# A change to a kernel

A Trainium2 kernel in Tile. Each change is traced through the code before it is run; then its result is given, and at the end why.

## The inputs

From the reference program:

~~~python
D_MODEL = 1024
BATCH = 1
SEQ = 512
DEPTH = 2
GRID_W = 64
CTX_LEN = 256
N_EVEN = (DEPTH + 1) // 2
N_ODD = DEPTH // 2
N_MOD = 6
POOL_WINDOWS = (2, 4, 8, 16)
POOL_GROUPS = len(POOL_WINDOWS)
D_POOL = D_MODEL // 2
POOL_GW = D_POOL // POOL_GROUPS
D_CONV = D_MODEL // 2
CONV_W = 31
AB_IN = D_POOL + 2 * D_CONV
AB_MIX = D_POOL + D_CONV
MLSTM_HEADS = 4
MLSTM_DH = D_MODEL // 8
D_MLSTM = MLSTM_HEADS * MLSTM_DH
MLSTM_CHUNK = 128
N_GATE = 4 * MLSTM_HEADS
ATT_QH = 8
ATT_KVH = 2
ATT_DH = D_MODEL // 16
ATT_GROUP = ATT_QH // ATT_KVH
ATT_BLOCK = 128
ROPE_THETA = 10000.0
ROPE_F = ATT_DH // 4
CD_SPLITS = (D_MLSTM, D_MLSTM, D_MLSTM, D_MLSTM, N_GATE, ATT_QH * ATT_DH, ATT_KVH * ATT_DH, ATT_KVH * ATT_DH)
CD_IN = sum(CD_SPLITS)
CD_CUTS = tuple(sum(CD_SPLITS[:i + 1]) for i in range(len(CD_SPLITS) - 1))
CD_MIX = D_MLSTM + ATT_QH * ATT_DH
PEER_HEADS = 8
PEER_NKEYS = 128
PEER_N = PEER_NKEYS * PEER_NKEYS
PEER_TOPK = 16
PEER_DKEY = 256
PEER_BLOCK = 128
~~~

The reference program's inputs, by name, type and shape:

~~~text
x: float32 [1, 512, 1024]
c: float32 [1, 1024]
ctx: float32 [1, 256, 1024]
c_ctx: float32 [1024]
mod_w: float32 [2, 1024, 6144]
mod_b: float32 [2, 6144]
ln_g: float32 [2, 2, 1024]
ln_b: float32 [2, 2, 1024]
ab_w_in: float32 [1, 1024, 1536]
pool_w: float32 [1, 4, 128, 128]
pool_ls: float32 [1, 512]
conv_w: float32 [1, 31, 512]
conv_b: float32 [1, 512]
conv_ln_g: float32 [1, 512]
conv_ln_b: float32 [1, 512]
ab_w_out: float32 [1, 1024, 1024]
cd_w_in: float32 [1, 1024, 2832]
mlstm_gate_b: float32 [1, 4, 4]
mlstm_norm_g: float32 [1, 512]
q_norm_g: float32 [1, 64]
k_norm_g: float32 [1, 64]
cd_w_out: float32 [1, 1024, 1024]
peer_w_q: float32 [2, 1024, 2048]
peer_keys: float32 [2, 2, 128, 128]
peer_u: float32 [2, 16384, 1024]
peer_v: float32 [2, 16384, 1024]
~~~

## The kernel

This version passes the check below. Parts that the changes do not touch are left out, as marked.

~~~python
import math
from contextlib import ExitStack, contextmanager, nullcontext
import numpy as np
import concourse.bass as bass
import concourse.tile as tile
from concourse import mybir
F32 = mybir.dt.float32
F32R = mybir.dt.float32r
BF16 = mybir.dt.bfloat16
I32 = mybir.dt.int32
U32 = mybir.dt.uint32
AF = mybir.ActivationFunctionType
OP = mybir.AluOpType
AX = mybir.AxisListType
P = 128
D = 1024
KB = D // P
NLAT, NCTX = 4, 2
NTOK = (NLAT + NCTX) * P
# ... lines 20 to 22 left out
HEADS = 8
TOPK = 16
NCHUNK = 128
GRP = 4
GG = 8
V_ORDER = (("w_lo", "w", "v_raw", "w_hi", "v_hi", "v_lo"), ("w", "v_hi", "v_raw", "w_hi", "w_lo", "v_lo"))
TG = 16
# ... lines 30 to 36 left out
RB = (4, 5)
AQ = 0
LG = (1, 0)
LAGS = (3, 4, 5, 6)
PA = (6, 12)
TM = (5, 5)
QL = (2, 2)
LM = (2, 4, 6, 8, 10, 12)
MQ = 1
XB = 3
MO = 1
# ... lines 48 to 53 stand in the diff
CONV_W = 31
ROPE_F = 16
class Tracked:
    def __init__(self, engine):
        self.engine, self.last = engine, None
    def matmul(self, *args, **kw):
        self.last = self.engine.matmul(*args, **kw)
        return self.last
    def transpose(self, *args, **kw):
        self.last = self.engine.transpose(*args, **kw)
        return self.last
def kernel_body(tc, a, out):
    nc = tc.nc
    V, S, G, PE, SP = nc.vector, nc.scalar, nc.gpsimd, Tracked(nc.tensor), nc.sync
# ... lines 68 to 76 stand in the diff
    def bcast(ap, n):
        return bass.AP(tensor=ap.tensor, offset=ap.offset, ap=[[0, P], [1, n]])
    kp = pool(ctx, "consts")
    dr = pool(ctx, "scratch", 1, DRAM)
    NL = NLAT * P
    def kt(shape, name, dt=F32):
        return kp.tile(shape, dt, name=name)
    small = kt([P, a["smalls"].shape[1]], "small")
    SP.dma_start(small, a["smalls"])
    off = [0]
    def part(*shape):
        n = int(np.prod(shape))
# ... lines 89 to 97 left out
    iota, row = kt([P, P], "iota"), kt([P, 1], "row")
    G.iota(iota, pattern=[[1, P]], base=0, channel_multiplier=0, allow_small_or_imprecise_dtypes=True)
    G.iota(row, pattern=[[1, 1]], base=0, channel_multiplier=1, allow_small_or_imprecise_dtypes=True)
    ident = kt([P, P], "ident")
    V.tensor_scalar(ident, iota, row, None, op0=OP.is_equal)
    iota16 = kt([P, TOPK], "iota16", BF16)
# ... lines 104 to 106 left out
    class Operand:
        class Cols:
            def __init__(self, parts):
                self.parts = parts
            def __getitem__(self, at):
                p, k, sl = at
                for c0, part in reversed(self.parts):
                    if sl.start >= c0:
                        return part[p, k, sl.start - c0:sl.stop - c0]
        def __init__(self, n, name, cut=None):
            self.stack = ExitStack()
            self.pool = p = pool(self.stack, name, side="right")
            self.bounds = [(0, n)] if cut is None else [(0, cut), (cut, n)]
            self.hi, self.lo = ([(c0, p.tile([P, KB, c1 - c0], F32R, name=f"{name}{z}{c0}")) for c0, c1 in self.bounds]
                                for z in "hl")
            self.hi, self.lo = (v[0][1] if cut is None else self.Cols(v) for v in (self.hi, self.lo))
            self.name = name
        def fill(self, b, src):
            for c0, c1 in self.bounds:
                split(self.hi[:, b, c0:c1], self.lo[:, b, c0:c1], src[:, c0:c1])
        def freed(self):
# ... lines 128 to 133 stand in the diff
    anchor, loaded, copied = [None], [None], [None]
    scT = kt([P, KB, 2], "scT")
    S.activation(scT, cT, AF.Silu)
    modT = [kt([P, 48, 2], f"modT{l}") for l in range(2)]
    mrow = [kt([P, P], f"mrow{i}") for i in range(2)]
    mcount = [0]
    for r in mrow:
        G.memset(r, 0.0)
    def mod_piece(l, j, w, pp, tag="small", bufs=2, after=None, queue=SP):
        nb = KB // len(w)
        ps = pp.tile([P, P], F32, name="modp", tag=tag, bufs=bufs)
        for k in range(KB):
            if k % nb == 0:
# ... lines 147 to 152 left out
        row = mrow[mcount[0] % 2]
        pt = pp.tile([P, P], F32, name="modt", tag=tag, bufs=bufs)
# ... lines 155 to 158 left out
        pt = pt.rearrange("p (g r) -> p g r", r=32)[:, :, :2]
# ... lines 160 to 163 left out
    def gate_rows(dst, l, blk, s, wp, pp, tag="small", bufs=2):
        for h in range(2):
            ps = pp.tile([P, 512], F32, name="gps", tag=tag, bufs=bufs)
            for b in range(4):
                dg = wp.tile([P, P], F32, name="gdiag", bufs=2)
                V.tensor_scalar(dg, ident, modT[l][:, blk + 4 * h + b, s:s + 1], None, op0=OP.mult)
                PE.matmul(ps[:, b * P:(b + 1) * P], ones, dg, start=True, stop=True)
            S.copy(dst[:, h * 512:(h + 1) * 512], ps)
    def rstd_of(r, var, eps, wp, shape, tag, bufs=2):
# ... lines 173 to 177 left out
        V.tensor_tensor(q, r, r, op=OP.mult)
        V.tensor_tensor(q, q, s, op=OP.mult)
        V.tensor_scalar(q, q, -0.5, 1.5, op0=OP.mult, op1=OP.add)
        V.tensor_tensor(r, r, q, op=OP.mult)
    def like(v, shape_of):
        return v if len(shape_of.shape) == len(v.shape) else v.rearrange("p (b n) -> p b n", n=P)
    def resid_norm(y, xsrc, gb, wp, bufs=2, tp=None, tmp=None, xb=2, cut=1):
        tp = tp or wp
        xt = tp.tile([P, D], F32, name="rl_x", bufs=xb)
        SP.dma_start(xt, xsrc)
        tmp = wp.tile([P, D], F32, name="rl_tmp", tag="rl_tmp", bufs=bufs) if tmp is None else tmp
# ... lines 189 to 202 left out
    def resid_ln(y, xsrc, dst, gb, lg, lb, wp, xo=None, bufs=2, tp=None, xb=2, cut=1):
        xt, tmp, mean, r = resid_norm(y, xsrc, gb, wp, bufs, tp, None, xb, cut)
        halves = [slice(h * D // cut, (h + 1) * D // cut) for h in range(cut)]
        for sl in halves:
            V.scalar_tensor_tensor(tmp[:, sl], tmp[:, sl], mean, lg[:, sl], op0=OP.subtract, op1=OP.mult)
        xo = xt if xo is None else xo
        for h, sl in enumerate(halves):
            V.scalar_tensor_tensor(xo[:, sl], tmp[:, sl], r, lb[:, sl], op0=OP.mult, op1=OP.add)
            (S if h else SP).dma_start(dst[:, sl], xo[:, sl])
    def normed(y, xsrc, gb, wp, bufs=2, tp=None, tmp=None, xb=2, cut=1):
        xt, tmp, mean, r = resid_norm(y, xsrc, gb, wp, bufs, tp, tmp, xb, cut)
        nb = wp.tile([P, 1], F32, name="rl_nb", bufs=2)
# ... lines 215 to 225 left out
    def affine(xn, dst, lg, lb, queue=SP):
        V.tensor_tensor(xn, xn, lg, op=OP.mult)
        V.tensor_tensor(xn, xn, lb, op=OP.add)
# ... lines 229 to 237 left out
    def split(hi, lo, src):
        copied[0] = S.copy(hi, src)
        return V.tensor_tensor(lo, src, hi.bitcast(F32), op=OP.subtract)
# ... lines 241 to 247 left out
    def chunk_parts(wp, bufs=2, tag="c"):
        return [wp.tile([P, KB, P], F32R, name=f"c_{z}", tag=f"{tag}_{z}", bufs=bufs) for z in ("hi", "lo")]
    def load_chunk(src, wp, bufs=2, tag="c", rbufs=3, parts=()):
        raw = wp.tile([P, KB, P], F32, name="c_raw", tag=tag + "_raw", bufs=rbufs)
        loaded[0] = SP.dma_start(raw, src)
        wh, wl = parts.pop() if parts else chunk_parts(wp, bufs, tag)
        anchor[0] = split(wh, wl, raw)
        return wh, wl
    def turn(hf, ps, xt, t, scale, shift, all_act=False, b0=0):
        s = 0 if t < NLAT else 1
        n = ps.shape[1]
        for i in range(n):
            b = b0 + i
            PE.transpose(ps[:, i], xt[:, b] if len(xt.shape) == 3 else xt[:, b * P:(b + 1) * P], ident)
        for i in range(n):
            b = b0 + i
            m, c = scale[:, b, s:s + 1], shift[:, b, s:s + 1]
            if i < n // 2 and not all_act:
                V.tensor_scalar(hf[:, b], ps[:, i], m, c, op0=OP.mult, op1=OP.add)
            else:
                S.activation(hf[:, b], ps[:, i], AF.Identity, bias=c, scale=m)
# ... lines 269 to 286 stand in the diff
        for s, g in enumerate(gb):
            gate_rows(g, l, 16, s, wp, pp, *small)
        lg = wp.tile([P, D], F32, name="lg")
        lb = wp.tile([P, D], F32, name="lb")
# ... lines 291 to 299 stand in the diff
            if hf is not None:
                parts_of(op, t, hf)
            affine(xn, x_d[2 * l][t], lg, lb, G)
        for t in ORDER[l]:
            yield t
# ... lines 305 to 320 stand in the diff
                    finish(*held)
            held = t, xn, None, None
        t, xn = held[:2]
# ... lines 324 to 335 stand in the diff
        wl = wp.tile([P, KB, D], F32R, name="wol")
        for k in range(KB):
            raw = rp.tile([P, D], F32, name="wo_raw", tag=tag, bufs=2)
            SP.dma_start(raw, src[k * P:(k + 1) * P])
            split(wh[:, k], wl[:, k], raw)
# ... lines 341 to 347 stand in the diff
    def mixer0(gt):
        with ExitStack() as es:
            xp = pool(es, "m0x")
            ec = ExitStack()
            cp = pool(ec, "m0c")
            e3 = ExitStack()
            ppS = pool(e3, "m0psS", 1, PSUM)
            ppB = pool(e3, "m0psB", 1, PSUM)
            e4 = ExitStack()
            wp = pool(e4, "m0w")
            ea = ExitStack()
            mw = pool(ea, "m0mod", side="right")
# ... lines 360 to 367 left out
            for k in range(KB):
                xt = wp.tile([P, NTOK], F32, name="xt", bufs=4)
# ... lines 370 to 376 left out
            def zchunk(m):
                wh, wl = load_chunk(a["ab_w_in"][m], wp, 2, "c", 2)
# ... lines 379 to 516 left out
            for g in range(4):
                sq = wp.tile([P, NTOK], F32, name="csq", bufs=2)
                for c0, o, ln in segs:
                    V.tensor_tensor(cacc[:, g, c0:c0 + ln], cacc[:, g, c0:c0 + ln], rs[:, o:o + ln], op=OP.mult)
                    S.activation(sq[:, o:o + ln], cacc[:, g, c0:c0 + ln], AF.Silu, bias=conv_lb[:, g:g + 1],
                                 scale=conv_g[:, g:g + 1])
                op.fill(4 + g, sq)
            e5.close()
            e3.close()
            xsrc = a["x_tok"].rearrange("(t p) d -> t p d", p=P)
            wp = pool(es, "po")
            pp = pool(es, "po_ps", 1, PSUM)
            def wops():
# ... lines 530 to 536 stand in the diff
    def cd_weights(wp, w0, n):
        raw = wp.tile([P, KB, 272], F32, name="t_raw", bufs=2)
        SP.dma_start(raw[:, :, :n], a["cd_w_tok"].rearrange("(b p) n -> p b n", p=P)[:, :, w0:w0 + n])
        wh = wp.tile([P, KB, 272], F32R, name="t_hi", bufs=2)
        wl = wp.tile([P, KB, 272], F32R, name="t_lo", bufs=2)
        split(wh[:, :, :n], wl[:, :, :n], raw[:, :, :n])
        return wh, wl
    def peer(op, l, gt, xdst):
        dense, gath = DENSE[l], GATH[l]
        nd, ng = len(dense), len(gath)
        n = nd * P
        ntg = n // TG
        KEPT = NCHUNK - KEEP[l]
        A_d = dr.tile([NCHUNK // GRP, P, GRP, n], F32, name=f"A_d{l}")
        G_d = dr.tile([P, ntg, P, TG], F32, name=f"G_d{l}")
        ps_, evg = ExitStack(), ExitStack()
        gp = pool(ps_, "gth")
        gate = [gp.tile([P, P], F32, name=f"g_gate{i}") for i in range(ng)]
        idx = [gp.tile([P, P], I32, name=f"g_idx{i}") for i in range(ng)]
        act = gp.tile([P, P], F32, name="g_act")
        pgt = [gp.tile([P, D], F32, name=f"pg{s}") for s in range(2 if l == 0 else 1)]
        def gather(i):
            acc, h = gt["acc"][:, i], gt["h"][:, i]
            for tab in range(2):
                for s in range(P):
                    row = gp.tile([P, D], F32, name="g_row", bufs=6)
                    G.indirect_dma_start(out=row, out_offset=None, in_=a[f"peer_{'uv'[tab]}{l}"],
                                         in_offset=bass.IndirectOffsetOnAxis(ap=idx[i][:, s:s + 1], axis=0))
                    w = act[:, s:s + 1]
                    if tab == 0:
                        V.scalar_tensor_tensor(row, row, 1.0, h, op0=OP.mult, op1=OP.mult, accum_out=w)
                    elif s == 0:
                        V.tensor_scalar(acc, row, w, None, op0=OP.mult)
                    else:
                        V.scalar_tensor_tensor(acc, row, w, acc, op0=OP.mult, op1=OP.add)
                    yield
                if tab == 0:
                    S.activation(act, act, AF.Gelu)
                    V.tensor_tensor(act, act, gate[i], op=OP.mult)
        def gathers():
            for i in range(ng):
                yield from gather(i)
        gq = gathers()
        state = {"g": 0}
# ... lines 581 to 590 left out
            qts = [cw.tile([P, 512], F32, name="qT", tag="at", bufs=2)]
            keys = wp.tile([P, 2, P], F32, name="keys")
            SP.dma_start(keys, a["keysT"][l])
            sv = wp.tile([P, nd + ng, 16, TOPK], F32, name="sv")
            sib = wp.tile([P, nd + ng, 16, TOPK], BF16, name="sib")
            def scores(m, ps, tiles):
                nt = len(tiles)
                qT = qts.pop() if qts else cw.tile([P, 512], F32, name="qT", tag="at", bufs=2)
                S.copy(qT[:, :nt * P], ps)
                ps2 = pp.tile([P, 4, P], F32, name="scps", tag="misc", bufs=4)
                si = wp.tile([P, 4, TOPK], U32, name="si", bufs=2)
                for i in range(nt):
                    PE.matmul(ps2[:, i], qT[:, i * P:(i + 1) * P], keys[:, m % 2], start=True, stop=True)
                for i, t in enumerate(tiles):
                    src = ps2[:, i]
                    s2 = wp.tile([P, P], F32, name="s2", bufs=2)
                    V.max(sv[:, t, m, 0:8], src)
                    V.max_index(si[:, i, 0:8], sv[:, t, m, 0:8], src)
                    V.match_replace(s2, sv[:, t, m, 0:8], src, NEG)
                    V.max(sv[:, t, m, 8:16], s2)
                    V.max_index(si[:, i, 8:16], sv[:, t, m, 8:16], s2)
                V.tensor_copy(sib[:, tiles[0]:tiles[0] + nt, m], si[:, :nt])
# ... lines 613 to 674 left out
                pt = pp.tile([P, 3, P], F32, name="ijps", tag="misc", bufs=4)
                for i in range(3):
                    PE.transpose(pt[:, i], fl[:, i], ident)
                tr = wp.tile([P, 3, P], F32, name="ijT", bufs=2)
# ... lines 679 to 685 left out
                    stg = wp.tile([P, P, TG], F32, name="stage", bufs=2)
                    for b in range(TG // W8):
                        n0 = g * TG + b * W8
                        o1 = wp.tile([P, W8, P], F32, name="o1", bufs=2)
                        o2 = wp.tile([P, W8, P], F32, name="o2", bufs=2)
# ... lines 691 to 697 left out
                        pg = pp.tile([P, W8, P], F32, name="gps", tag="misc", bufs=4)
# ... lines 699 to 728 left out
                    vp["gg"].append(vp["pool"].tile([P, ntg, GG, TG], F32, name="gg", bufs=2))
# ... lines 730 to 784 left out
                ps = pp.tile([P, 512], F32, name="ups", bufs=3)
# ... lines 786 to 790 left out
                at = cw.tile([P, 512], F32, name="at", bufs=2)
# ... lines 792 to 797 left out
                ps = pp.tile([P, 512], F32, name="ups", bufs=3)
# ... lines 799 to 817 left out
                ps = pp.tile([P, 512], F32, name="ups", bufs=3)
# ... lines 819 to 842 left out
        g0 = state["g"]
        with ExitStack() as es:
# ... lines 845 to 847 left out
            lg = lp.tile([P, D], F32, name="lg")
            lb = lp.tile([P, D], F32, name="lb")
# ... lines 850 to 875 left out
                           (nd - 1, 1): lambda: turned_tile(gath[0], 0, gt["acc"][:, 0], plain),
                           (nd - 1, 3): lambda: turned_tile(gath[1], 1, gt["acc"][:, 1], plain)}
# ... lines 878 to 895 left out
            with ExitStack() as e2:
# ... lines 897 to 902 left out
                for turn_, c in enumerate([*first, *range(0, KEPT, GRP)]):
# ... lines 904 to 911 left out
                        tl = {z: wp.tile([P, *sz], dt, name=z, bufs=b) for z, sz, dt, b in kinds if z != "v_raw" or i % 2 == 0}
# ... lines 913 to 927 left out
                    def mm(t, i, halves=(0, 1)):
                        vh, vl, wh, wl = ops[i]
                        sl = slice(t * P, (t + 1) * P)
                        for j, (s, m) in enumerate(((wh, vh), (wh, vl), (wl, vh))):
                            for h in halves:
                                PE.matmul(res[t][:, h * 512:(h + 1) * 512], s[:, sl], m[:, h * 512:(h + 1) * 512],
                                          start=done + i == 0 and j == 0, stop=done + i == NCHUNK - 1 and j == 2)
# ... lines 935 to 943 left out
                    else:
                        last(mm)
            evg.close()
            nxt = None
            if l == 0:
                pre = ExitStack()
                wp = pool(pre, "m1w", side="right")
                with behind_norm():
                    ready = [cd_weights(wp, *CD_FIRST[i]) for i in range(2)]
                nxt = Operand(NTOK, "opb"), pre, wp, ready
                for t, hf in turned:
                    low = parts_of(nxt[0], t, hf)
                with tc.issue_after(low.ins):
                    for f in state["store"]:
# ... lines 958 to 963 stand in the diff
        order = ((4, 5, 0, 1, 2, 3), (5, 4, 3, 2, 1, 0))
        with ExitStack() as es:
            ap = pool(es, "m1a")
            em = ExitStack()
            am = pool(em, "m1m")
            ks = am.tile([P, 6, 512], F32, name="ks")
            vx = am.tile([P, 6, H4, P + 1], F32, name="vx")
            so = [gt["h" if t > 1 else "acc"][:, 0, t % 2 * 512:t % 2 * 512 + 512] for t in range(NLAT)]
            gkv = ap.tile([P, 6, 272], F32, name="gkv")
            qT = am.tile([P, H4, NL], F32, name="mqT")
            aq = ap.tile([P, 8, NL], F32R, name="aq")
# ... lines 975 to 983 left out
            sh = [P, 6, H4]
# ... lines 985 to 987 left out
            with ExitStack() as e2:
                pr = pool(e2, "m1p")
                pp = pool(e2, "m1_ps", 1, PSUM)
# ... lines 991 to 1166 left out
                for m in range(H4):
                    wh, wl = load_chunk(a["cd_w_q"][m], wp, 2, "t", 2)
                    ps = pp.tile([P, NL], F32, name="qps", tag="tps", bufs=5)
                    mm_chunk(ps, wh, wl, op.hi, op.lo, NL)
                    S.copy(qT[:, m], ps)
                    if m % 2:
                        mod()
                for q_ in later + gates:
                    for _ in q_:
                        pass
                later.clear()
                group("v", 0, 512, 256)
                mod()
                group("v", 256, 768, 256)
                group("o", 0, 1024, 256)
# ... lines 1182 to 1188 stand in the diff
                SM = [wp.tile([P, NLAT, 2, 2, P], F32, name=f"sm{d}") for d in range(2)]
                pp = pool(e2, "m1b_ps", 1, PSUM)
                e4 = ExitStack()
                pm = pool(e4, "m1b_pm", 1, PSUM)
                mix = wa.tile([P, NLAT, D], F32, name="mix")
                hs = wp.tile([P, NLAT, 512], F32, name="hs")
                ng = wp.tile([P, 512], F32, name="normg")
                SP.dma_start(ng, bcast(a["norm_g"], 512))
                C = [[wp.tile([P, H4, P + 1], F32, name=f"C{d}{z}") for z in range(2)] for d in range(2)]
                seen = set()
                def wide(name):
                    return pp.tile([P, D], F32, name=name, tag="asps", bufs=2)
# ... lines 1201 to 1302 left out
                        live[t, kv] = (pp.tile([P, 4, DH], F32, name="po", bufs=1),
                                       wa.tile([P, 4, 1], F32, name="asum", bufs=2))
# ... lines 1305 to 1324 left out
                def att_sum(i):
                    t, kv, j = flat[i]
                    pT = live.pop(i)
                    po, sm = live[t, kv]
                    for k in range(6):
                        PE.matmul(po[:, j], pT[:, k], gkv[:, k, 144 + kv * DH:144 + (kv + 1) * DH], start=k == 0, stop=k == 5)
                    if j == 3:
                        V.reciprocal(sm, sm)
                        c0 = 512 + 4 * kv * DH
                        V.tensor_tensor(mix[:, t, c0:c0 + 4 * DH].rearrange("p (h d) -> p h d", d=DH),
                                        po, sm.to_broadcast([P, 4, DH]), op=OP.mult)
                def mix_T(t, half):
                    sl = slice(t * P, (t + 1) * P)
                    ps = state["quad"](4)
# ... lines 1339 to 1345 stand in the diff
                    for i in range(n + 2):
                        if i < n:
                            att_scores(i)
                            yield
                        if 1 <= i <= n:
                            att_turn(i - 1)
                            yield
                        if i >= 2:
                            att_sum(i - 2)
                            yield
                            if i % 8 == 1:
                                yield from mixed(flat[i - 2][0])
# ... lines 1358 to 1367 left out
                halves = []
# ... lines 1369 to 1381 left out
                def fill(n=1):
                    for _ in range(n):
                        step(todo)
# ... lines 1385 to 1389 left out
                while step(mk) != "end":
                    fill()
                rounds = 0
                while scans:
                    for gen in list(scans):
                        if step(gen) == "end":
                            scans.remove(gen)
                        rounds += 1
                        fill(UB[rounds % len(UB)])
                state["scans"] = 0
                em.close()
                e4.close()
                wo = pool(es, "m1wo")
# ... lines 1403 to 1409 stand in the diff
                def wops():
                    return pj.tile([P, D], F32, name="wops", bufs=1) if busy else wide("wops")
# ... lines 1412 to 1418 stand in the diff
                    mix_T(t, 0)
                    ready.add(t)
                    fill(2)
                while busy:
                    busy = step(todo) != "end"
                    count += 1
                    for _ in range(PW[1 + count % (len(PW) - 1)]):
                        if need is None or need in ready:
                            need = step(proj)
                for _ in proj:
                    pass
        return op
    with ExitStack() as es:
        gt = gather_state(0, es)
        op = mixer0(gt)
        nxt = peer(op, 0, gt, x_d[1])
# ... lines 1435 to 1441 stand in the diff
    return np.ascontiguousarray(w.reshape(KB, P, m // P, P).transpose(2, 1, 0, 3))
def host(inp):
    f = {k: np.asarray(v) for k, v in inp.items()}
    x = np.concatenate([f["x"][0], f["ctx"][0]], 0)
    o = {"x_tok": np.ascontiguousarray(x),
         "xT": np.ascontiguousarray(x.T.reshape(KB, P, NTOK).transpose(1, 0, 2))}
    cc = np.stack([f["c"][0], f["c_ctx"]], -1)
    def cols(v):
        return v.reshape(-1, P).T
    sm = [cc.reshape(KB, P, 2).transpose(1, 0, 2).reshape(P, -1),
          f["mod_b"].reshape(2, 48, P).transpose(2, 0, 1).reshape(P, -1),
          cols(f["pool_ls"][0]),
          f["conv_w"][0].reshape(CONV_W, 4, P).transpose(2, 1, 0).reshape(P, -1),
# ... lines 1455 to 1457 left out
    o["smalls"] = np.ascontiguousarray(np.concatenate(sm, 1))
    o["mod_w"] = np.ascontiguousarray(f["mod_w"].reshape(2, KB, P, 12, 512).transpose(0, 3, 2, 1, 4))
    o["ln_g"], o["ln_b"] = f["ln_g"], f["ln_b"]
    o["ab_w_in"] = chunks(f["ab_w_in"][0])
    o["pool_w"] = np.ascontiguousarray(f["pool_w"][0].transpose(1, 0, 2))
    pinv = np.ones((4, 776), np.float32)
    for g in range(4):
        h = 1 << g
        for o0, n in ((0, 512), (520, 256)):
            t = np.arange(n)
            pinv[g, o0:o0 + n] = np.float32(1) / (np.clip(t + h, 0, n) - np.clip(t - h, 0, n)).astype(np.float32)
    o["pinv"] = pinv
# ... lines 1470 to 1478 stand in the diff
        [w[:, 512:2048], w[:, 2064:2576], w[:, 2048:2064], w[:, 2576:]], 1))
    o["gate_b"] = np.ascontiguousarray(f["mlstm_gate_b"][0].reshape(16))
    o["norm_g"], o["qn_g"], o["kn_g"] = f["mlstm_norm_g"][0], f["q_norm_g"][0], f["k_norm_g"][0]
    o["cd_w_out"] = f["cd_w_out"][0]
    t = np.arange(NLAT * P)
    fr = (np.float32(10000.0) ** (-np.arange(ROPE_F, dtype=np.float32) / np.float32(ROPE_F))).astype(np.float32)
    ang = [(v.astype(np.float32)[:, None] * fr).astype(np.float32) for v in (t // 64, t % 64)]
    cos = np.concatenate([np.cos(g) for g in ang for _ in range(2)], 1)
    sin = np.concatenate([z * np.sin(g) for g in ang for z in (-1, 1)], 1)
    o["rope"] = np.stack([cos, sin]).astype(np.float32)
# ... lines 1489 to 1501 left out
~~~

## The check

Each version is built for the chip and then run in the instruction-level simulator with its race detector on. The run must end, and the outputs must be finite and agree with the reference within bounds. A version can fail by a data race, a semaphore race, a deadlock, NaN or inf, wrong values, a read of memory that it has not written, or a refusal by the build. The simulator fills memory that was never written with NaN and refuses most reads of bytes that still belong to an earlier tile. Tile gives a tile its slot at its first write; tiles of one tag take their slots in the order in which the code first writes them, while other ready work may be reordered; a deadlock over slots is found when the kernel is built. The race detector takes semaphore waits and drains, with what follows from them, as order. Queue order serves between TensorE's matmuls and transposes, except in the row-tile case below; on another engine it does not order a compute instruction's write after an earlier compute instruction's read, whatever the distance. It also counts as data races, when nothing orders them, two engines on one PSUM bank and 32-partition quadrant, reads included; two matmuls from different row tiles of one tiling mode into one bank and quadrant; and two Pool instructions in which different Q7 cores both read or both write the same 16 partitions, the cores being counted from each operand's start partition. A wait on an engine's compute instruction covers its earlier compute instructions. Most reads of SBUF or PSUM bytes last written under another tensor's name are refused, padding included.

## Change 1, to the kernel above

~~~diff
--- before.py
+++ after.py
@@ -48,6 +48,10 @@
 PW = (0, 1)
 KEEP = (8, 8)
 GD = (100, 100)
+ROWS = 6
+LAG_G = 2
+RING = 15
+FRONT_SHARE = 1.2
 COST = {"build": (1.03, .73, .85), "gather": (1.15, 1.46, 0), "cand": (1.14, 0, 0), "top": (1.0, 0, 0), "top2": (.67, 0, 0),
         "eq": (1.2, 0, 0), "tree": (.8, 0, 0), "gates": (1.0, 0, .6), "none": (0, 0, 0)}
 NEG = -3.0e38
@@ -68,9 +72,9 @@
     ctx = ExitStack()
     PSUM = bass.MemoryType.PSUM
     DRAM = bass.MemoryType.DRAM
-    DENSE = ([0, 1, 2, 3], [0, 1, 2])
-    GATH = ([4, 5], [3])
-    ORDER = ([4, 5, 0, 1, 2, 3], [3, 0, 1, 2])
+    DENSE = ([0, 1, 2, 3], [0, 1])
+    GATH = ([4, 5], [3, 2])
+    ORDER = ([4, 5, 0, 1, 2, 3], [3, 2, 0, 1])
     def pool(stack, name, bufs=1, space=None, side="left"):
         return stack.enter_context(tc.tile_pool(name=name, bufs=bufs, space=space, reuse_waits="tile") if space
                                    else tc.tile_pool(name=name, bufs=bufs, side=side, reuse_waits="tile"))
@@ -128,6 +132,17 @@
             c0, c1 = self.bounds[1]
             return [self.pool.tile([P, KB, c1 - c0], F32, name=f"{self.name}{z}f", tag=f"{self.name}{z}{c0}")[:, :, :P]
                     for z in "hl"]
+        def close(self):
+            self.stack.close()
+    class Whole:
+        def __init__(self, n, name):
+            self.stack = ExitStack()
+            self.pool = pool(self.stack, name, side="right")
+            self.t = self.pool.tile([P, KB, n], F32, name=name)
+        def room(self, shape, name):
+            return self.pool.tile(shape, F32, name=name)
+        def cols(self, t):
+            return self.t[:, :, t * P:(t + 1) * P]
         def close(self):
             self.stack.close()
     x_d = [dr.tile([NTOK // P, P, D], F32, name=f"x_d{i}") for i in range(3)]
@@ -269,18 +284,19 @@
     def parts_of(op, t, hf):
         sl = slice(t * P, (t + 1) * P)
         return split(op.hi[:, :, sl], op.lo[:, :, sl], hf)
-    def peer_hT(l, t, xt, mod, gt, wp, wide, n):
+    def peer_hT(op, l, t, xt, mod, gt, wp, wide, n):
         dense = t in DENSE[l]
-        hf = (wp.tile([P, KB, P], F32, name="hf", bufs=2 - l) if dense else
+        hf = (op.cols(t) if l else wp.tile([P, KB, P], F32, name="hf", bufs=2) if dense else
               gt["acc"][:, GATH[l].index(t)].rearrange("p (b n) -> p b n", n=P))
         for b0 in range(0, KB, n):
             turn(hf, wide(n), xt, t, *mod, b0=b0)
-            yield hf if dense else None
+            yield hf if dense and l == 0 else None
         for b0 in range(0, 0 if dense else KB, n):
             ps = wide(n)
             for b in range(n):
                 PE.transpose(ps[:, b], hf[:, b0 + b], ident)
-            S.copy(gt["h"][:, GATH[l].index(t), b0 * P:(b0 + n) * P], ps.rearrange("p b n -> p (b n)"))
+            h = gt["hs"][GATH[l].index(t)] if l else gt["h"][:, GATH[l].index(t)]
+            S.copy(h[:, b0 * P:(b0 + n) * P], ps.rearrange("p b n -> p (b n)"))
             yield None
     def proj_rows(l, wp, pp, small):
         gb = [wp.tile([P, D], F32, name=f"gb{s}") for s in range(2 if l == 0 else 1)]
@@ -291,9 +307,10 @@
         SP.dma_start(lg, bcast(a["ln_g"][l, 0], D))
         SP.dma_start(lb, bcast(a["ln_b"][l, 0], D))
         return gb, lg, lb
-    def proj_out(op, l, wh, wl, xsrc, gt, wp, rows, wops, turned, nb, lags):
+    def proj_out(op, l, wts, xsrc, gt, wp, rows, wops, turned, nb, lags):
         gb, lg, lb = rows
         mod, held = fold(2 * l, l, 24, 32), None
+        pairs = [(op.t, wts[0])] if l else [(op.hi, wts[0]), (op.hi, wts[1]), (op.lo, wts[0])]
         def finish(t, xn, q, hf):
             for hf_ in q:
                 hf = hf_ or hf
@@ -305,16 +322,15 @@
             ps = wops()
             sl = slice(t * P, (t + 1) * P)
             for k in range(KB):
-                for m, w, first, last in ((op.hi, wh, k == 0, False), (op.hi, wl, False, False),
-                                          (op.lo, wh, False, k == KB - 1)):
+                for i, (m, w) in enumerate(pairs):
                     for h in range(2):
                         PE.matmul(ps[:, h * 512:(h + 1) * 512], m[:, k, sl], w[:, k, h * 512:(h + 1) * 512],
-                                  start=first, stop=last)
+                                  start=k + i == 0, stop=(k, i) == (KB - 1, len(pairs) - 1))
                 if held is not None and k in lags:
-                    q = held[2] or peer_hT(l, *held[:2], mod, gt, wp, turned, nb)
+                    q = held[2] or peer_hT(op, l, *held[:2], mod, gt, wp, turned, nb)
                     held = *held[:2], q, next(q, None) or held[3]
                 yield None
-            spare = op.freed() if t == ORDER[l][-1] else [None]
+            spare = [None] if t != ORDER[l][-1] else [gt["acc"][:, 0]] if l else op.freed()
             xn = normed(ps, xsrc[t], gb[0 if t < NLAT else 1], wp, 2, xb=2 - l, tmp=spare[0])
             if held is not None:
                 with behind_norm():
@@ -324,12 +340,14 @@
         with behind_norm():
             V.tensor_tensor(xn, xn, like(lg, xn), op=OP.mult)
             V.tensor_tensor(xn, xn, like(lb, xn), op=OP.add)
-            G.dma_start(x_d[2 * l][t].rearrange("p (b n) -> p b n", n=P), xn)
+            G.dma_start(x_d[2 * l][t] if l else x_d[2 * l][t].rearrange("p (b n) -> p b n", n=P), xn)
         def tail(pp):
+            hf = op.cols(t) if l else spare[1]
             for b0 in range(0, KB, 4):
-                turn(spare[1], pp.tile([P, 4, P], F32, name="hps", tag="misc", bufs=4), xn, t,
+                turn(hf, pp.tile([P, 4, P], F32, name="hps", tag="misc", bufs=4), xn, t,
                      modT[l][:, 32:40], modT[l][:, 24:32], b0=b0)
-            parts_of(op, t, spare[1])
+            if l == 0:
+                parts_of(op, t, hf)
         op.tail = tail
     def load_wout(src, wp, rp, tag="wo_raw"):
         wh = wp.tile([P, KB, D], F32R, name="woh")
@@ -341,7 +359,7 @@
         return wh, wl
     def gather_state(l, stack):
         gp = pool(stack, f"gt{l}")
-        ng = len(GATH[l])
+        ng = 1 if l else len(GATH[l])
         return {"pool": gp, "acc": gp.tile([P, ng, D], F32, name="g_acc"),
                 "h": gp.tile([P, ng, D], F32, name="g_h")}
     LATE = [(0, 10), (0, 11)] + [(1, j) for j in range(4)]
@@ -530,7 +548,7 @@
                 return pp.tile([P, D], F32, name="wops", bufs=2)
             def hps(n):
                 return pp.tile([P, n, P], F32, name="hps", bufs=2)
-            for _ in proj_out(op, 0, *wts, xsrc, gt, wp, proj_rows(0, wp, pp, ("hps", 2)), wops, hps, KB, (5, 7)):
+            for _ in proj_out(op, 0, wts, xsrc, gt, wp, proj_rows(0, wp, pp, ("hps", 2)), wops, hps, KB, (5, 7)):
                 pass
         return op
     CD_FIRST = ((2048, 272), (1536, 256))
@@ -958,6 +976,315 @@
                         f()
         ps_.close()
         return nxt
+    def peer_streams(op, l, gt, xdst):
+        dense, gath = DENSE[l], GATH[l]
+        nd, ng = len(dense), len(gath)
+        n, nr = nd * P, (nd + ng - 1) * P
+        ntg = n // TG
+        G_d = dr.tile([P, NCHUNK // GG, ntg, GG, TG], F32, name=f"G_d{l}")
+        es, ef = ExitStack(), ExitStack()
+        gp = pool(es, "ps_g")
+        gate = [gp.tile([P, P], F32, name=f"g_gate{i}") for i in range(ng)]
+        idx = [gp.tile([P, P], I32, name=f"g_idx{i}") for i in range(ng)]
+        pg = gp.tile([P, D], F32, name="pg")
+        accs = [gt["acc"][:, 0], *(gp.tile([P, D], F32, name=f"g_acc{i}") for i in range(1, ng))]
+        wp = pool(ef, "ps_f")
+        pp = pool(ef, "ps_fps", 1, PSUM)
+        keys = wp.tile([P, 2, P], F32, name="keys")
+        SP.dma_start(keys, a["keysT"][l])
+        iotab = wp.tile([P, P], BF16, name="iotab")
+        V.tensor_copy(iotab, iota)
+        sv = wp.tile([P, nd + ng, 16, TOPK], F32, name="sv")
+        sib = wp.tile([P, nd + ng, 16, TOPK], BF16, name="sib")
+        def scores(m, ps, tiles):
+            nt = len(tiles)
+            qT = wp.tile([P, nr], F32, name="qT", bufs=2)[:, :nt * P]
+            S.copy(qT, ps)
+            ps2 = pp.tile([P, 4, P], F32, name="scps", tag="misc", bufs=4)
+            for i in range(nt):
+                PE.matmul(ps2[:, i], qT[:, i * P:(i + 1) * P], keys[:, m % 2], start=True, stop=True)
+            for i, t in enumerate(tiles):
+                src = ps2[:, i]
+                si = wp.tile([P, TOPK], U32, name="si", bufs=2)
+                s2 = wp.tile([P, P], F32, name="s2", bufs=2)
+                V.max(sv[:, t, m, 0:8], src)
+                V.max_index(si[:, 0:8], sv[:, t, m, 0:8], src)
+                V.match_replace(s2, sv[:, t, m, 0:8], src, NEG)
+                V.max(sv[:, t, m, 8:16], s2)
+                V.max_index(si[:, 8:16], sv[:, t, m, 8:16], s2)
+                V.tensor_copy(sib[:, t, m], si)
+                yield "score"
+        chosen = {}
+        def select(t):
+            top = wp.tile([P, HEADS, TOPK], F32, name="top", bufs=2)
+            pos = wp.tile([P, HEADS, TOPK], U32, name="pos", bufs=2)
+            v4 = sv[:, t].rearrange("p (h s) k -> p h s k", s=2)
+            s4 = sib[:, t].rearrange("p (h s) k -> p h s k", s=2)
+            HB = HEADS // 2
+            sh4 = [P, HB, TOPK, TOPK]
+            ijg = wp.tile([P, 3, HEADS, TOPK], F32, name="ijg", bufs=2)
+            for h0 in (0, HB):
+                hs = slice(h0, h0 + HB)
+                cand = wp.tile(sh4, F32, name="cand", bufs=1)
+                V.tensor_tensor(cand, v4[:, hs, 0, :].unsqueeze(3).to_broadcast(sh4),
+                                v4[:, hs, 1, :].unsqueeze(2).to_broadcast(sh4), op=OP.add)
+                yield "cand"
+                for h in range(HB):
+                    src = cand[:, h].rearrange("p a b -> p (a b)")
+                    s2 = wp.tile([P, 256], F32, name="c2", bufs=1)
+                    V.max(top[:, h0 + h, 0:8], src)
+                    V.max_index(pos[:, h0 + h, 0:8], top[:, h0 + h, 0:8], src)
+                    V.match_replace(s2, top[:, h0 + h, 0:8], src, NEG)
+                    yield "top"
+                    V.max(top[:, h0 + h, 8:16], s2)
+                    V.max_index(pos[:, h0 + h, 8:16], top[:, h0 + h, 8:16], s2)
+                    yield "top2"
+                eqs = []
+                for s in range(2):
+                    pi = wp.tile([P, HB, TOPK], U32, name="pi", bufs=2)
+                    if s == 0:
+                        V.tensor_scalar(pi, pos[:, hs], 4, None, op0=OP.logical_shift_right)
+                    else:
+                        V.tensor_scalar(pi, pos[:, hs], 15, None, op0=OP.bitwise_and)
+                    eq = wp.tile(sh4, BF16, name="eq", bufs=2)
+                    S.copy(eq, pi.unsqueeze(3).to_broadcast(sh4))
+                    eqs.append(eq)
+                for s, eq in enumerate(eqs):
+                    V.tensor_tensor(eq, eq, iota16.unsqueeze(1).unsqueeze(1).to_broadcast(sh4), op=OP.is_equal)
+                    V.tensor_tensor(eq, eq, s4[:, hs, s, :].unsqueeze(2).to_broadcast(sh4), op=OP.mult)
+                    yield "eq"
+                    w = TOPK // 2
+                    while w > 1:
+                        V.tensor_tensor(eq[:, :, :, :w], eq[:, :, :, :w], eq[:, :, :, w:2 * w], op=OP.add)
+                        w //= 2
+                    V.tensor_tensor(ijg[:, s, hs].unsqueeze(3), eq[:, :, :, 0:1], eq[:, :, :, 1:2], op=OP.add)
+                    yield "tree"
+            e = wp.tile([P, HEADS, TOPK], F32, name="gexp", bufs=1)
+            V.tensor_tensor(e, top, top[:, :, 0:1].to_broadcast([P, HEADS, TOPK]), op=OP.subtract)
+            S.activation(e, e, AF.Exp)
+            sm = wp.tile([P, HEADS], F32, name="gsum", bufs=2)
+            V.tensor_reduce(sm, e, AX.X, OP.add)
+            V.reciprocal(sm, sm)
+            fl = ijg.rearrange("p s h k -> p s (h k)")
+            smb = sm.unsqueeze(2).to_broadcast([P, HEADS, TOPK])
+            if t in gath:
+                i = gath.index(t)
+                V.tensor_tensor(gate[i].rearrange("p (h k) -> p h k", k=TOPK), e, smb, op=OP.mult)
+                V.scalar_tensor_tensor(idx[i], fl[:, 0], float(P), fl[:, 1], op0=OP.mult, op1=OP.add)
+                yield "gates"
+                return
+            V.tensor_tensor(ijg[:, 2], e, smb, op=OP.mult)
+            V.tensor_scalar(ijg[:, 0], ijg[:, 0], -1.0, None, op0=OP.mult)
+            pt = pp.tile([P, 3, P], F32, name="ijps", tag="misc", bufs=4)
+            for i in range(3):
+                PE.transpose(pt[:, i], fl[:, i], ident)
+            tr = wp.tile([P, 3, P], F32, name="ijT", bufs=2)
+            S.copy(tr, pt)
+            jb = wp.tile([P, P], BF16, name="jT", bufs=2)
+            S.copy(jb, pt[:, 1])
+            chosen[t] = tr, jb
+            yield "gates"
+        W8, W4 = 4, 4
+        def build(t):
+            tr, jb = chosen.pop(t)
+            sh = [P, W8, P]
+            for g in range(P // TG):
+                stg = wp.tile([P, P, TG], F32, name="stage", bufs=2)
+                for b in range(TG // W8):
+                    n0 = g * TG + b * W8
+                    nb = slice(n0, n0 + W8)
+                    o1 = wp.tile(sh, F32, name="o1", bufs=2)
+                    oe = wp.tile(sh, BF16, name="oe", bufs=2)
+                    o2 = wp.tile(sh, F32, name="o2", bufs=2)
+                    for i in range(W8):
+                        S.activation(o1[:, i], iota, AF.Abs, bias=tr[:, 0, n0 + i:n0 + i + 1])
+                    S.activation(o1, o1, AF.Relu, bias=1.0, scale=-1.0)
+                    V.tensor_tensor(oe, iotab.unsqueeze(1).to_broadcast(sh), jb[:, nb].unsqueeze(2).to_broadcast(sh),
+                                    op=OP.is_equal)
+                    V.tensor_tensor(o2, oe, tr[:, 2, nb].unsqueeze(2).to_broadcast(sh), op=OP.mult)
+                    for i4 in range(0, W8, W4):
+                        pq = pp.tile([P, W4, P], F32, name="gps", tag="misc", bufs=4)
+                        for i in range(W4):
+                            PE.matmul(pq[:, i], o1[:, i4 + i], o2[:, i4 + i], start=True, stop=True)
+                        n1 = b * W8 + i4
+                        S.copy(stg[:, :, n1:n1 + W4].rearrange("p i n -> p n i"), pq)
+                    yield "build"
+                tg = (dense.index(t) * P) // TG + g
+                SP.dma_start(G_d[:, :, tg], stg.rearrange("p (q c) m -> p q (c m)", c=GG))
+        def gather(i):
+            acc, h = accs[i], gt["hs"][i]
+            late = []
+            def add(s, row, w):
+                if s == 0:
+                    V.tensor_scalar(acc, row[:, D:], w, None, op0=OP.mult)
+                else:
+                    V.scalar_tensor_tensor(acc, row[:, D:], w, acc, op0=OP.mult, op1=OP.add)
+            for s in range(P):
+                row = gp.tile([P, 2 * D], F32, name="g_row", bufs=ROWS)
+                G.indirect_dma_start(out=row, out_offset=None, in_=a[f"peer_uv{l}"],
+                                     in_offset=bass.IndirectOffsetOnAxis(ap=idx[i][:, s:s + 1], axis=0))
+                d, w = (gp.tile([P, 1], F32, name=f"g_{z}", bufs=4) for z in "dw")
+                V.scalar_tensor_tensor(row[:, :D], row[:, :D], 1.0, h, op0=OP.mult, op1=OP.mult, accum_out=d)
+                S.activation(d, d, AF.Gelu)
+                S.activation(w, d, AF.Copy, scale=gate[i][:, s:s + 1])
+                late.append((s, row, w))
+                if len(late) > LAG_G:
+                    add(*late.pop(0))
+                yield "slot"
+            for args in late:
+                add(*args)
+        clock = {"pe": 0.0, "dve": 0.0, "dma": 0.0}
+        PAY = {"score": (1.75, 0, .25), "cand": (1.14, 0, 0), "top": (1.25, 0, 0), "top2": (.85, 0, 0), "eq": (1.4, 0, 0),
+               "tree": (1.05, 0, 0), "gates": (1.0, 0, .6), "build": (2.0, 1.5, 1.8), "slot": (2.75, 2.65, 0)}
+        def pay(kind):
+            for z, v in zip(("dve", "dma", "pe"), PAY[kind]):
+                clock[z] += v
+        state = {"slots": 0, "front": 0.0}
+        def gathers():
+            for i in range(ng):
+                for kind in gather(i):
+                    state["slots"] += 1
+                    yield kind
+                state["gathered"] = i + 1
+        def choice():
+            yield from select(dense[0])
+            for t, u in zip(dense, [*dense[1:], gath[1]]):
+                gens = [build(t), select(u)]
+                while gens:
+                    for q in list(gens):
+                        kind = next(q, None)
+                        if kind is None:
+                            gens.remove(q)
+                        else:
+                            yield kind
+        state["gathered"] = 0
+        slots, front = [gathers()], [choice()]
+        def fill(pe, dma=0.0):
+            clock["pe"] += pe
+            clock["dma"] = max(clock["dma"], clock["pe"] - 12.0) + dma
+            clock["dve"] = max(clock["dve"], clock["pe"] - 12.0)
+            while clock["dve"] < clock["pe"]:
+                first = front and (state["front"] <= 0 or state["slots"] >= P or not slots)
+                if not (front or slots):
+                    break
+                kind = next((front if first else slots)[0], None)
+                if kind is None:
+                    (front if first else slots).clear()
+                    continue
+                pay(kind)
+                state["front"] += PAY[kind][0] * (1 if first else -FRONT_SHARE)
+        h1 = op.cols(gath[0])
+        held = {}
+        def query(m):
+            if m % 2 == 0:
+                held[0] = wp.tile([P, 2, KB, P], F32, name="q_raw", tag="stage", bufs=2)
+                SP.dma_start(held[0], a["peer_wq"][l, m:m + 2].rearrange("m p k n -> p m k n"))
+            return held[0][:, m % 2]
+        for m in range(16):
+            raw = query(m)
+            ps = pp.tile([P, 512], F32, name="ups", bufs=4)
+            for k in range(KB):
+                PE.matmul(ps[:, :P], raw[:, k], h1[:, k], start=k == 0, stop=k == KB - 1)
+            for _ in scores(m, ps[:, :P], gath[:1]):
+                pass
+            if m == 7:
+                op.tail(pp)
+        for _ in select(gath[0]):
+            pass
+        gate_rows(pg, l, 40, 0, wp, pp, "misc", 4)
+        rp = pool(es, "ps_r", side="right")
+        rest = [*dense, *gath[1:]]
+        clock["dve"] = clock["pe"] = clock["dma"] = 0.0
+        for m in range(16):
+            raw = query(m)
+            ps = pp.tile([P, 512], F32, name="ups", bufs=4)
+            for k in range(KB):
+                PE.matmul(ps[:, :nr], raw[:, k], op.t[:, k, :nr], start=k == 0, stop=k == KB - 1)
+            for kind in scores(m, ps[:, :nr], rest):
+                pay(kind)
+            fill(5.2, 1.3)
+        ring, u = [], 0
+        NP = NCHUNK // 2
+        def u_pair(pool_, tag, bufs):
+            nonlocal u
+            raw = rp.tile([P, 2, KB, P], F32, name="u_raw", bufs=3)
+            SP.dma_start(raw, a[f"uT{l}"][u])
+            ps = pool_.tile([P, 2, n], F32, name="ups", tag=tag, bufs=bufs)
+            for i in range(2):
+                for k in range(KB):
+                    PE.matmul(ps[:, i], raw[:, i, k], op.t[:, k, :n], start=k == 0, stop=k == KB - 1)
+            at = rp.tile([P, 2, n], F32, name="at", bufs=RING)
+            S.activation(at, ps, AF.Gelu)
+            ring.append(at)
+            u += 1
+            fill(6.95, 2.65)
+        while u < RING and front:
+            u_pair(pp, "ups", 4)
+        while front:
+            fill(7.0)
+        ef.close()
+        pp = pool(es, "ps_ps", 1, PSUM)
+        lp = pool(es, "ps_l")
+        vp = pool(es, "ps_v")
+        lg = lp.tile([P, D], F32, name="lg")
+        lb = lp.tile([P, D], F32, name="lb")
+        SP.dma_start(lg, bcast(a["ln_g"][l, 1], D))
+        SP.dma_start(lb, bcast(a["ln_b"][l, 1], D))
+        res = [pp.tile([P, D], F32, name=f"res{i}") for i in range(nd)]
+        vv = a[f"peer_v{l}"].rearrange("(i c) d -> i c d", c=NCHUNK)
+        gg = None
+        ended, tail = 0, []
+        def mm(ops, c, i, t, halves=(0, 1)):
+            w, v = ops
+            for h in halves:
+                PE.matmul(res[t][:, h * 512:(h + 1) * 512], w[:, i, t * P:(t + 1) * P], v[:, i, h * 512:(h + 1) * 512],
+                          start=c + i == 0, stop=c + i == NCHUNK - 1)
+        def out_of(t, y, g0=None, cut=1):
+            resid_ln(y, x_d[2 * l][t], xdst[t], pg, lg, lb, lp, xo=g0, bufs=2, tp=lp, xb=2, cut=cut)
+        for j in range(NP):
+            c = 2 * j
+            if c % GG == 0:
+                gg = vp.tile([P, ntg, GG, TG], F32, name="gg", bufs=2)
+                SP.dma_start(gg, G_d[:, c // GG])
+            v = vp.tile([P, 2, D], F32, name="v_raw", bufs=2)
+            SP.dma_start(v, vv[:, c:c + 2])
+            w = vp.tile([P, 2, n], F32, name="w", bufs=2)
+            if not ring:
+                u_pair(pp, "ups", 8 - 2 * nd)
+            at = ring.pop(0)
+            for i in range(2):
+                G.tensor_tensor(w[:, i].rearrange("p (t m) -> p t m", m=TG), at[:, i].rearrange("p (t m) -> p t m", m=TG),
+                                gg[:, :, c % GG + i], op=OP.mult)
+            ops = w, v
+            if j < NP - 2:
+                for i in range(2):
+                    for t in range(nd):
+                        mm(ops, c, i, t)
+            else:
+                tail.append((ops, c))
+            fill(6.85, 3.4)
+            if u < NP:
+                u_pair(pp, "ups", 8 - 2 * nd)
+            while ended < state["gathered"]:
+                y = accs[ended]
+                out_of(gath[ended], y, y)
+                ended += 1
+        for i_, t in enumerate(dense):
+            cut = 2 if i_ == nd - 1 else 1
+            for hs in ((0,), (1,)) if cut == 2 else ((0, 1),):
+                for ops, c in tail:
+                    for i in range(2):
+                        mm(ops, c, i, i_, hs)
+            out_of(t, res[i_], None, cut)
+            for q in slots:
+                for _ in q:
+                    pass
+            while ended < state["gathered"]:
+                y = accs[ended]
+                out_of(gath[ended], y, y)
+                ended += 1
+        es.close()
+        op.close()
     H4 = 4
     DH = 64
     def mixer1(op, pre, wp, ready, gt):
@@ -1182,7 +1509,8 @@
                 group("o", 256, 1280, 256)
             op.close()
             pre.close()
-            op = Operand(NL, "opc", len(DENSE[1]) * P)
+            op = Whole(NL, "opc")
+            gt["hs"] = [gt["h"][:, 0], op.room([P, D], "g_h1")]
             with ExitStack() as e2:
                 wp = pool(em, "m1b")
                 wa = pool(e2, "m1t", side="right")
@@ -1339,7 +1667,7 @@
                     for b in range(4):
                         PE.transpose(ps[:, b], mix[:, t, (4 * half + b) * P:(4 * half + b + 1) * P], ident)
                     b4 = slice(4 * half, 4 * half + 4)
-                    split(op.hi[:, b4, sl], op.lo[:, b4, sl], ps)
+                    (V.tensor_copy if half else S.copy)(op.t[:, b4, sl], ps)
                 ready, state = set(), {"scans": 2, "quad": lambda n: wide("asps")[:, :512].rearrange("p (b n) -> p b n", n=P)}
                 def heads():
                     n = len(flat)
@@ -1403,7 +1731,9 @@
                 po = pool(es, "po")
                 pj = pool(e2, "po_ps", 1, PSUM)
                 fill(PA[0])
-                wts = load_wout(a["cd_w_out"], wo, po, "rl_tmp")
+                wts = [wo.tile([P, KB, D], F32, name="wo")]
+                for k in range(KB):
+                    SP.dma_start(wts[0][:, k], a["cd_w_out"][k * P:(k + 1) * P])
                 fill(PA[1])
                 with tc.issue_after(PE.last.ins):
                     rows = proj_rows(1, po, pj, ("quad", 1))
@@ -1412,7 +1742,7 @@
                 def quad(n):
                     return pj.tile([P, n, P], F32, name="quad", bufs=1)
                 state["quad"] = quad
-                proj = proj_out(op, 1, *wts, x_d[1], gt, po, rows, wops, quad, 4, LAGS)
+                proj = proj_out(op, 1, wts, x_d[1], gt, po, rows, wops, quad, 4, LAGS)
                 need, count, busy = None, 0, True
                 fill(PW[0])
                 for t in halves:
@@ -1435,7 +1765,7 @@
     with ExitStack() as es:
         gt = gather_state(1, es)
         op = mixer1(*nxt, gt)
-        peer(op, 1, gt, out.rearrange("(t p) d -> t p d", p=P))
+        peer_streams(op, 1, gt, out.rearrange("(t p) d -> t p d", p=P))
     ctx.close()
 def chunks(w):
     k, m = w.shape
@@ -1470,9 +1800,11 @@
     o["ab_w_out"] = f["ab_w_out"][0]
     o["peer_wq"] = np.stack([chunks(f["peer_w_q"][l]) for l in range(2)])
     o["keysT"] = np.ascontiguousarray(f["peer_keys"].transpose(0, 3, 1, 2))
-    o["uT"] = np.ascontiguousarray(f["peer_u"].reshape(2, P, NCHUNK, KB, P).transpose(0, 2, 4, 3, 1))
-    for l in range(2):
-        o[f"peer_u{l}"], o[f"peer_v{l}"] = f["peer_u"][l], f["peer_v"][l]
+    uT = f["peer_u"].reshape(2, P, NCHUNK, KB, P).transpose(0, 2, 4, 3, 1)
+    o["uT"] = np.ascontiguousarray(uT[:1])
+    o["uT1"] = np.ascontiguousarray(uT[1].reshape(NCHUNK // 2, 2, P, KB, P).transpose(0, 2, 1, 3, 4))
+    o["peer_u0"], o["peer_v0"], o["peer_v1"] = f["peer_u"][0], f["peer_v"][0], f["peer_v"][1]
+    o["peer_uv1"] = np.concatenate([f["peer_u"][1], f["peer_v"][1]], 1)
     w = f["cd_w_in"][0]
     o["cd_w_q"] = chunks(w[:, :512])
     o["cd_w_tok"] = np.ascontiguousarray(np.concatenate(
~~~

### Trace

Step 1. The hunks, in order.
- Constants: `ROWS = 6`, `LAG_G = 2`, `RING = 15`, `FRONT_SHARE = 1.2`.
- Layer 1 becomes `DENSE` [0, 1], `GATH` [3, 2], `ORDER` [3, 2, 0, 1].
- `Whole`: one F32 tile `t` of [P, KB, n], with `room` and `cols`.
- `peer_hT`: layer 1 writes `op.cols(t)`, and the rows go to `gt["hs"]`.
- `proj_out`: a `pairs` list, new start/stop flags, and `spare` from `gt["acc"]`. The tail writes `op.cols(t)`.
- `gather_state`: one slot for layer 1.
- `peer_streams`: new pools ps_g, ps_f, ps_fps, ps_r, ps_ps, ps_l and ps_v; a new DRAM `G_d`; generators `choice` and `gathers`, paced by `fill`.
- `mixer1`: `Whole` as `op`, plain copies in `mix_T`, and an F32 `wo` loaded by 8 DMAs.
- Host: `uT1`, `peer_uv1`, `peer_v1`.

Step 2. `proj_out` flags. For layer 0, `k + i == 0` holds only at k=0, i=0, and stop is (7, 2). For layer 1 they are (0, 0) and (7, 0). Each half of `ps` is one 2 KiB bank, so each bank gets one start and one stop. This matches the removed flags.

Step 3. Could `peer_hT` index `gt["acc"][:, 1]` for t=2, where only one slot exists? `op.cols(t) if l else ...` picks the first branch at l=1, so that index is never evaluated. `gt["hs"][1]` is the `g_h1` tile of the `opc` pool, written by `S.copy(h[:, ...])` for t=2. No bounds fault here.

Step 4. The tail. `op.tail` reads `xn` after `mixer1` has closed `po`. The last tile passes `tmp=spare[0]`, which is `gt["acc"][:, 0]`, in a pool that still lives. The body of `normed` is left out, so whether `xn` is that buffer is not visible; the old code relied on the same arrangement through `op.freed()`. Columns of t=1 in `op.t` are written at m == 7 of the first query loop. That loop reads only `op.cols(3)`, so the tail comes before the read of `op.t[:, k, :nr]`, with nr = 384.

Step 5. PSUM. ps_fps holds `misc` × 4 and `ups` × 4, all one bank wide ([P, 4, P] F32 is 2 KiB, and [P, 2, 256] is 2 KiB), which makes 8. ps_ps holds two `res` of two banks each and `ups` × 4, again 8. In `u_pair` the second group's start clears bits in the bank of the first, but the first is already complete and only its data is read, which is harmless by the Trainium skill's PSUM page.

Step 6. SBUF in the last phase, bytes per partition. ps_g: 1024 + 1024 + 4096 + 4096 + 6 × 8192 + about 256 = 59648. `opc`: 20480. `gt1`: 8192. ps_r: 3 × 8192 + 15 × 2048 = 55296. ps_l: about 24900. ps_v: 16384 + 16384 + 4096 = 36864. The sum is about 205400 of about 212,800. Some constants are left out; the printed ones come to a few KiB, so the total is not closed but shows no overflow.

Step 7. Ring lifetimes. In `gather`, slot s keeps rows s, s-1 and s-2 alive, against 6 rows and 4 of each of `d` and `w`. For `at`, `ring.pop(0)` and its `G.tensor_tensor` readers precede the `u_pair` that needs a sixteenth tile, so the freed slot is the oldest one.

Step 8. Is `idx[1]` written before `gather(1)`? After 128 yields `state["slots"] >= P` makes `first` true while `front` remains, so `gathers` is not resumed until `choice`, which ends with select(gath[1]), is exhausted. Closed by that condition.

Step 9. Is `sv` complete before `select(dense[0])` reads it? The first query loop calls `scores(m, ps[:, :P], gath[:1])`, so it writes only `sv[:, 3]`. Tiles 0, 1 and 2 get their `sv` rows in the second loop, one m per trip. Within that same loop stands `fill(5.2, 1.3)`, and `front` already holds `choice()`.

Step 10. Trip m=0 of the second loop, by hand. Clocks start at 0. Three "score" yields pay dve 3 × 1.75 = 5.25 and pe 3 × .25 = .75. `fill(5.2, 1.3)` gives pe = 5.95, and dve = max(5.25, -6.05) = 5.25. `while clock["dve"] < clock["pe"]` is entered. `state["front"]` is 0.0, so `state["front"] <= 0` makes `first` true, and `next` runs `choice` into `select(0)`. Its first instruction is `V.tensor_tensor(cand, v4[:, hs, 0, :]..., v4[:, hs, 1, :]...)` with hs = 0:4, which covers `sv[:, 0, m]` for m = 0 to 7.

Step 11. Which of those are written? Only m=0 of tile 0. The writes of m = 1 to 7 are `V.max(sv[:, t, m, 0:8], src)` on later trips. No condition in `fill` or `choice` tests the trip number. Tile orders accesses from the code's order, so the later writes become writes after this read and cannot supply it. The bytes of `sv` lie in ps_f, opened after `mixer1` closed its pools, so they hold either another tile's data or NaN. The read is certain on every schedule.

Step 12. Would a slot deadlock at build come earlier, through `q_raw` and `stage` sharing two slots? The surplus per trip is about .7, or 11.2 over 16 trips, shared with gather slots. One half of `select` alone costs about 14, so no `build` runs while `held[0]` is needed.

Step 13. Build-time shape. `SP.dma_start(G_d[:, :, tg], stg.rearrange("p (q c) m -> p q (c m)", c=GG))` pairs [P, 16, 8, 16] with [P, 16, 128]. The element counts and order agree; whether the builder demands equal ranks is not stated. It stays a lesser risk.

Step 14. Host layouts. `uT1` is [64, P, 2, KB, P], matching `u_raw`. `peer_uv1` rows have 2048 values, matching `g_row`. Expert i × 128 + c agrees between `idx`, `vv` and `uT1`.

Step 15. Weighing. The early `select` is met at the first trip of the second query loop and does not depend on timing. The DMA rank question would come earlier, but only if the builder refuses it. The forecast is a read of `sv` entries of tile 0 that have not been written.

Verdict before the run: it reads memory that it has not written, or goes out of bounds (chance of passing: 6 in 100).

### Result

The version read memory that it had not written, or went out of bounds.

~~~text
RuntimeError: Attempt to read data for sbuf tensor sv_23458 (id: 3257) accessed memory that's potentially conflicting with
  - wo_22863 (line 1734, 
~~~

## Trying a fix

Steps 9 to 11 found this. The message, cut after "line 1734", names `sv`: its bytes last belonged to `wo`, the tile that line allocates. A repair must keep `choice()` out of `front` until the second query loop has written `sv` and `sib` for all of `rest`.

~~~diff
--- before.py
+++ after.py
@@ -1159,5 +1159,5 @@
                             yield kind
         state["gathered"] = 0
-        slots, front = [gathers()], [choice()]
+        slots, front = [gathers()], []
         def fill(pe, dma=0.0):
             clock["pe"] += pe
@@ -1204,4 +1204,5 @@
                 pay(kind)
             fill(5.2, 1.3)
+        front.append(choice())
         ring, u = [], 0
         NP = NCHUNK // 2
~~~

With `front` empty, `fill` in the query loop draws only from `gathers`: about five slots for the 11.2 of surplus, far below P, using `idx[0]`, `gate[0]` and `gt["hs"][0]`, all written. `choice` starts after trip m=15. No tile is added, and `q_raw` and `stage` no longer interleave. The risk left is a later fault that this stop hid, in the last phase or in left-out lines. Chance of passing: 77 in 100.

The patched version passed the check.

The run confirms that `sv` is complete when `choice` starts and that no later fault was hidden; it is no run on a chip. The patch cures the fault. It gives up overlap between `select` and the second query loop, more than the first half needs: "hs = 0:4" reads only m = 0 to 7. "A repair must keep `choice()` out of `front`" is too strict: a test in `fill` on the trips done, made before each step of `choice`, would also serve. "No longer interleave" is wrong too: by the count of step 12 no `build` could run in the query loop before the patch either, so `q_raw` and `stage` did not interleave there.

## Why change 1 failed

The deciding rule is code order: Tile takes dependencies from it, so a write traced after a read cannot supply that read. The simulator's refusal of another tile's bytes makes the slip visible. Before the change layer 1 ran `peer`; `peer_streams`, with this clock and this loop, is new, and nothing in it held `choice` back. A chip would be harmed as well: it would choose candidates from leftover bytes.

The trace in hindsight. The forecast was right. Steps 9 to 11 decided it: `sv` filled one m per trip, 5.25 against 5.95 on the first trip, and a `select` that needs m = 0 to 7. Recounted: pools of about 205400 bytes, 8 PSUM banks in each phase, nr = 384, about 14.4 for half a `select`.

Step 11 left the contents as another tile's data or NaN; the message names `wo`, in a list that is cut after that entry. Step 13's rank doubt is settled too: the patched version keeps that DMA and was built. Step 6 left constants unseen, and the patched version fits. Step 4 rested on the body of `normed`, left out; the patched version passed with that arrangement unchanged.

To carry over. When work is moved into a generator that a cost clock advances, find for each of its steps the earliest trip on which it can run, and check that everything the step reads has been written by earlier code; a clock balance is no such guard.
